# Start of the first FFN up-projection: order of input loads, the first accumulated products, and engine placement of the early copies and splits

A Trainium2 kernel in Tile, reviewed for correctness before it was run.

## The reference

~~~python
import jax, jax.numpy as jnp
from jax import lax
import numpy as np
D_MODEL = 1024
BATCH = 1
SEQ = 1024
DEPTH = 1
HEAD_DIM = 64
HEADS_PER_GROUP = 4
DILATED_GROUPS = ((128, 1), (512, 4), (2048, 16))
N_GROUPS = len(DILATED_GROUPS)
N_ATTN_HEADS = N_GROUPS * HEADS_PER_GROUP
ATTN_WIDTH = N_ATTN_HEADS * HEAD_DIM
ATTN_OUT_WIDTH = HEADS_PER_GROUP * HEAD_DIM
ROT_DIM = HEAD_DIM // 4
ROPE_THETA = 500000.0
BLOCK = 128
POOL_WINDOWS = (2, 4, 8, 16)
POOL_GROUP_WIDTH = 128
POOL_WIDTH = len(POOL_WINDOWS) * POOL_GROUP_WIDTH
N_BRANCHES = 2
IN_WIDTH = 3 * ATTN_WIDTH + POOL_WIDTH + N_BRANCHES * D_MODEL
D_FF = 2816
RMS_EPS = 1e-6
kernel_name = "hybrid_dilated_attn_pool_macaron_block"
def rms_norm(x, g):
    xf = x.astype(jnp.float32)
    y = xf * lax.rsqrt(jnp.mean(xf * xf, axis=-1, keepdims=True) + RMS_EPS)
    return (y * g.astype(jnp.float32)).astype(x.dtype)
def swiglu(x, w1, w3, w2):
    return (jax.nn.silu(x @ w1) * (x @ w3)) @ w2
def rope_tables(seq):
    pos = jnp.arange(seq, dtype=jnp.float32)
    inv = ROPE_THETA ** (-jnp.arange(0, ROT_DIM, 2, dtype=jnp.float32) / ROT_DIM)
    ang = pos[:, None] * inv[None, :]
    return jnp.cos(ang), jnp.sin(ang)
def apply_partial_rope(x, cos, sin):
    xf = x.astype(jnp.float32)
    half = ROT_DIM // 2
    x1, x2 = xf[..., :half], xf[..., half:ROT_DIM]
    c, s = cos[None, :, None, :], sin[None, :, None, :]
    out = jnp.concatenate([x1 * c - x2 * s, x2 * c + x1 * s, xf[..., ROT_DIM:]], axis=-1)
    return out.astype(x.dtype)
def dilated_window_attention(q, k, v, window, dilation):
    B, S, H, Dh = q.shape
    r = dilation
    L = S // r
    n_back = window // r
    nb = -(-L // BLOCK)
    Lp = nb * BLOCK
    def to_blocks(t):
        t = t.reshape(B, L, r, H, Dh).transpose(0, 2, 1, 3, 4)
        t = jnp.pad(t, ((0, 0), (0, 0), (0, Lp - L), (0, 0), (0, 0)))
        return t.reshape(B, r, nb, BLOCK, H, Dh)
    def band(t):
        prev = jnp.pad(t[:, :, :-1], ((0, 0), (0, 0), (1, 0), (0, 0), (0, 0), (0, 0)))
        return jnp.concatenate([prev, t], axis=3)
    qb = to_blocks(q)
    kk = band(to_blocks(k))
    vv = band(to_blocks(v))
    s = jnp.einsum('brnqhd,brnkhd->brnhqk', qb, kk).astype(jnp.float32) * (Dh ** -0.5)
    qi = jnp.arange(BLOCK)[:, None]
    kj = jnp.arange(2 * BLOCK)[None, :]
    dist = qi + BLOCK - kj
    key_pos = (jnp.arange(nb)[:, None, None] - 1) * BLOCK + kj[None]
    allowed = (dist >= 0)[None] & (dist <= n_back)[None] & (key_pos >= 0)
    s = jnp.where(allowed[None, None, :, None], s, -jnp.inf)
    m = jnp.max(s, axis=-1, keepdims=True)
    p = jnp.exp(s - m)
    l = jnp.sum(p, axis=-1, keepdims=True)
    o = jnp.einsum('brnhqk,brnkhd->brnqhd', p, vv.astype(jnp.float32)) / jnp.swapaxes(l, 3, 4)
    lse = (m + jnp.log(l))[..., 0]
    o = o.reshape(B, r, Lp, H, Dh)[:, :, :L].transpose(0, 2, 1, 3, 4).reshape(B, S, H, Dh)
    lse = lse.transpose(0, 1, 2, 4, 3).reshape(B, r, Lp, H)[:, :, :L].transpose(0, 2, 1, 3).reshape(B, S, H)
    return o, lse
def dilated_mixture_attention(q, k, v):
    B, S = q.shape[:2]
    cos, sin = rope_tables(S)
    q = apply_partial_rope(q, cos, sin)
    k = apply_partial_rope(k, cos, sin)
    outs, lses = [], []
    for g, (window, dilation) in enumerate(DILATED_GROUPS):
        hs = slice(g * HEADS_PER_GROUP, (g + 1) * HEADS_PER_GROUP)
        o, lse = dilated_window_attention(q[:, :, hs], k[:, :, hs], v[:, :, hs], window, dilation)
        outs.append(o)
        lses.append(lse)
    alpha = jax.nn.softmax(jnp.stack(lses, axis=0), axis=0)
    o = jnp.sum(alpha[..., None] * jnp.stack(outs, axis=0), axis=0)
    return o.reshape(B, S, ATTN_OUT_WIDTH).astype(v.dtype)
def multiscale_pool(p, w_pool, pool_scale):
    B, S, C = p.shape
    pf = p.astype(jnp.float32)
    cs0 = jnp.concatenate([jnp.zeros((B, 1, C), jnp.float32), jnp.cumsum(pf, axis=1)], axis=1)
    outs = []
    for gi, win in enumerate(POOL_WINDOWS):
        cs = slice(gi * POOL_GROUP_WIDTH, (gi + 1) * POOL_GROUP_WIDTH)
        c = cs0[..., cs]
        lagged = jnp.pad(c[:, :S - win + 1], ((0, 0), (win - 1, 0), (0, 0)))
        cnt = jnp.minimum(jnp.arange(1, S + 1), win).astype(jnp.float32)[None, :, None]
        outs.append((c[:, 1:] - lagged) / cnt - pf[..., cs])
    d = jnp.stack(outs, axis=2).astype(p.dtype)
    y = jnp.einsum('bsgc,gcd->bsgd', d, w_pool).reshape(B, S, C)
    return y * pool_scale
def setup_inputs(seed: int = 0) -> dict:
    key = jax.random.key(seed)
    ks = jax.random.split(key, 20)
    f32 = jnp.float32
    def nrm(k, shape, fan_in):
        return jax.random.normal(k, shape, f32) * (fan_in ** -0.5)
    def gain(k, shape):
        return 1.0 + 0.02 * jax.random.normal(k, shape, f32)
    L = DEPTH
    return {
        "x": jax.random.normal(ks[0], (BATCH, SEQ, D_MODEL), f32),
        "ffn1_norm": gain(ks[1], (L, D_MODEL)),
        "ffn1_w1": nrm(ks[2], (L, D_MODEL, D_FF), D_MODEL),
        "ffn1_w3": nrm(ks[3], (L, D_MODEL, D_FF), D_MODEL),
        "ffn1_w2": nrm(ks[4], (L, D_FF, D_MODEL), D_FF),
        "mix_norm": gain(ks[5], (L, D_MODEL)),
        "w_in": nrm(ks[6], (L, D_MODEL, IN_WIDTH), D_MODEL),
        "w_branch_attn": nrm(ks[7], (L, ATTN_OUT_WIDTH, D_MODEL), ATTN_OUT_WIDTH),
        "w_branch_pool": nrm(ks[8], (L, POOL_WIDTH, D_MODEL), POOL_WIDTH),
        "pool_w": nrm(ks[9], (L, len(POOL_WINDOWS), POOL_GROUP_WIDTH, POOL_GROUP_WIDTH), POOL_GROUP_WIDTH),
        "pool_scale": gain(ks[10], (L, POOL_WIDTH)),
        "w_out": nrm(ks[11], (L, D_MODEL, D_MODEL), D_MODEL),
        "ffn2_norm": gain(ks[12], (L, D_MODEL)),
        "ffn2_w1": nrm(ks[13], (L, D_MODEL, D_FF), D_MODEL),
        "ffn2_w3": nrm(ks[14], (L, D_MODEL, D_FF), D_MODEL),
        "ffn2_w2": nrm(ks[15], (L, D_FF, D_MODEL), D_FF),
        "final_norm": gain(ks[16], (D_MODEL,)),
    }
def reference(x, ffn1_norm, ffn1_w1, ffn1_w3, ffn1_w2, mix_norm, w_in, w_branch_attn, w_branch_pool,
              pool_w, pool_scale, w_out, ffn2_norm, ffn2_w1, ffn2_w3, ffn2_w2, final_norm):
    B, S, D = x.shape
    h = x
    for l in range(DEPTH):
        h = h + 0.5 * swiglu(rms_norm(h, ffn1_norm[l]), ffn1_w1[l], ffn1_w3[l], ffn1_w2[l])
        u = rms_norm(h, mix_norm[l])
        proj = u @ w_in[l]
        o = 0
        q = proj[..., o:o + ATTN_WIDTH].reshape(B, S, N_ATTN_HEADS, HEAD_DIM); o += ATTN_WIDTH
        k = proj[..., o:o + ATTN_WIDTH].reshape(B, S, N_ATTN_HEADS, HEAD_DIM); o += ATTN_WIDTH
        v = proj[..., o:o + ATTN_WIDTH].reshape(B, S, N_ATTN_HEADS, HEAD_DIM); o += ATTN_WIDTH
        pz = proj[..., o:o + POOL_WIDTH]; o += POOL_WIDTH
        gates = jax.nn.sigmoid(proj[..., o:o + N_BRANCHES * D_MODEL].reshape(B, S, N_BRANCHES, D_MODEL))
        y_attn = dilated_mixture_attention(q, k, v) @ w_branch_attn[l]
        y_pool = multiscale_pool(pz, pool_w[l], pool_scale[l]) @ w_branch_pool[l]
        merged = gates[:, :, 0] * y_attn + gates[:, :, 1] * y_pool
        h = h + merged @ w_out[l]
        h = h + 0.5 * swiglu(rms_norm(h, ffn2_norm[l]), ffn2_w1[l], ffn2_w3[l], ffn2_w2[l])
    return rms_norm(h, final_norm)
_drawn_inputs = setup_inputs
def setup_inputs(seed=0):
    import zlib
    import numpy as np
    out = dict(_drawn_inputs(seed))
    spreads = {}
    factors = {'ffn1_norm': 6.117,
     'mix_norm': 5.766,
     'pool_scale': 17.093,
     'ffn2_norm': 24.269,
     'final_norm': 8.19}
    for name, (base, spread) in spreads.items():
        noise = np.random.default_rng([zlib.crc32(name.encode()), seed]).standard_normal(out[name].shape)
        drawn = base * np.exp(spread * noise) if base else spread * noise
        out[name] = __import__('jax').numpy.asarray(drawn.astype(out[name].dtype))
    for name, factor in factors.items():
        out[name] = (out[name] * factor).astype(out[name].dtype)
    return out
~~~

## The kernel before

This version passed the check below.

Parts that the change does not touch are left out, as marked.

~~~python
import math
from contextlib import ExitStack
import numpy as np
import concourse.bass as bass
import concourse.tile as tile
from concourse import mybir
from concourse._compat import with_exitstack
F32 = mybir.dt.float32
F32R = mybir.dt.float32r
AF = mybir.ActivationFunctionType
OP = mybir.AluOpType
AX = mybir.AxisListType
P = 128
S = 1024
D = 1024
NT = S // P
KT = D // P
DFF = 2816
NFT = DFF // P
EPS = 1e-6
HALF = 512
HD = 64
SC = HD ** -0.5
GROUPS = 3
HPAIRS = 2
POOL_WINDOWS = (2, 4, 8, 16)
NEG = -1.0e30
RAW_BUFS = 7
TMP_BUFS = 3
# ... lines 30 to 36 left out
class Stream:
# ... lines 38 to 46 left out
    def load(self):
        while self.n_loaded < self.end and self.room():
# ... lines 49 to 51 left out
            t = self.pool.tile([P, 1024], F32, tag="raw", bufs=RAW_BUFS, name=f"raw{j}") if not place else place[0](f"raw{j}")
# ... lines 53 to 72 left out
NPAIR = NFT // 2
PAIRS = [slice(j, min(j + 2, NPAIR)) for j in range(0, NPAIR, 2)]
APART = (13, 14, 22, 23, 37, 38)
# ... lines 76 to 78 left out
DOWN = [
# ... lines 80 to 87 left out
MIX = []
# ... lines 89 to 93 left out
AHEAD = 4
def three(hi_lo_l, hi_lo_r):
    lh, ll = hi_lo_l
    rh, rl = hi_lo_r
# ... lines 98 to 127 left out
):
    nc = tc.nc
    ve, ac, gp, pe = nc.vector, nc.scalar, nc.gpsimd, nc.tensor
    def sbuf(name, side="left", bufs=1):
        return tc.tile_pool(name=name, bufs=bufs, side=side, reuse_waits="tile")
# ... lines 133 to 135 left out
    psum = ctx.enter_context(tc.tile_pool(name="psum", bufs=4, space=bass.MemoryType.PSUM))
    dram = ctx.enter_context(tc.tile_pool(name="dram", bufs=1, space=bass.MemoryType.DRAM))
    def bank(tag, name):
        return psum.tile([P, HALF], F32, tag=tag, name=name)
    def tmp(name):
        return keep.tile([P, 1024], F32, tag="tmp", bufs=TMP_BUFS, name=name)
    def row(name):
        return keep.tile([P, 1024], F32, tag="raw", bufs=RAW_BUFS, name=name)
    def h_tile(name):
        return keep.tile([P, D], F32, tag="h", bufs=NT, name=name)
    means = consts.tile([P, NT], F32, name="means")
    roots = consts.tile([P, NT], F32, name="roots")
    less = consts.tile([P, KT], F32, name="less")
    ident = consts.tile([P, P], F32, name="ident")
    ones = consts.tile([P, P], F32, name="ones")
    mhalf = consts.tile([P, 1], F32, name="mhalf")
    halves = {sign: consts.tile([P, NT], F32, name=f"halves{sign}") for sign in (1, -1)}
    fours = consts.tile([P, 4], F32, name="fours")
    consts.tile([P, 8], F32, name="pad")
# ... lines 155 to 157 left out
    h_dram = [[dram.tile([P, D], F32, name=f"h{i}_dram{t}") for t in range(NT)] for i in range(2)]
    def load_gain(src, name):
        t = keep.tile([P, D], F32, tag="gain", bufs=1, name=f"gain_{name}")
# ... lines 161 to 192 left out
    LATE = [([(pool_w, (512,))], None, 512)] + [([(w_ab[d], (768,))], None, 768) for d in range(KT)]
# ... lines 194 to 199 left out
    late_w = [dram.tile([P, 2, late[2]], F32, name=f"late_w{i}") for i, late in enumerate(LATE)]
# ... lines 201 to 210 left out
    def squares(t, out):
        inv[t] = small.tile([P, 2], F32, tag="nst", name=f"nst_{t}")
        ac.activation(out, h[t], AF.Square, accum_out=inv[t][:, 0:1])
    def inverse(t):
        st = inv[t]
        ve.tensor_scalar(st[:, 0:1], st[:, 0:1], 1.0 / D, EPS, op0=OP.mult, op1=OP.add)
        gp.tensor_tensor(st[:, 1:2], st[:, 0:1], mhalf, op=OP.pow)
    def scaled(t, out, gain):
        ve.scalar_tensor_tensor(out, h[t], inv.pop(t)[:, 1:2], gain, op0=OP.mult, op1=OP.mult)
    def norm_rows(t, gain, name, alloc=row):
        y = alloc(f"hn_{name}{t}")
        squares(t, y)
# ... lines 223 to 225 left out
    SUMS = ("t4", "b22", "b11", "t2", "b21", "t3", "t1")
    LOWS, HIGHS = slice(0, HALF), slice(HALF, S)
    def sums_of_x(pool, name, order, **kw):
        return {
            s: tuple(pool.tile([P, 4, HALF], F32R, name=f"x{part}_{s}_{name}", **kw) for part in ("hi", "lo"))
            for s in order
        }
    class Sevens:
# ... lines 234 to 239 left out
        def half_tile(self, tag, n):
            return self.fs.tile([P, HALF], F32, tag=tag, bufs=4, name=f"{tag}_{self.name}{n}")
        def split(self, src, n, eng=None):
            w = self.fw.tile([P, 2, HALF], F32R, tag="wc", bufs=4, name=f"wc_{self.name}{n}")
# ... lines 244 to 255 left out
    ORDER = (1, 6, 2, 7, 5, 4, 3)
    class Quad:
# ... lines 258 to 262 left out
        def get(self):
            r = raws.get()
            self.a += [r[:, :HALF], r[:, HALF:]]
        def operand(self, m, eng=None):
            if m in self.w:
                return
            self.summed(m)
            self.w[m] = self.sv.split(self.src.pop(m), f"{self.n}{m}", eng)
        def summed(self, m, whole=True, eng=ve):
# ... lines 272 to 301 left out
            self.src[m] = src
        def run(self, m, back=True):
            if m not in self.w:
                self.operand(m)
# ... lines 306 to 342 left out
    class Entry:
        def __init__(self, sv, todo, low, more):
            self.sv, self.todo, self.low, self.more = sv, todo, low, more
            self.banks = {}
        def operand(self, i):
            if i < len(self.todo):
                self.todo[i][0].operand(self.todo[i][1], gp)
# ... lines 350 to 353 left out
        def run(self, high, after, first=0):
            X = self.sv.X
# ... lines 356 to 444 left out
    class Pair:
# ... lines 446 to 455 left out
        def fetch_a(self):
            if self.led is not None:
                nc.sync.dma_start(self.place(0, slice(HALF, S)), self.led[0])
        def fetch_b(self):
            if self.led is not None:
# ... lines 461 to 466 left out
        def a(self, m):
            self.a_out(m, self.A.run(m))
        def b(self, m):
            self.b_out(m, self.B.run(m))
        def a_out(self, m, p):
            lows, highs = slice(0, HALF), slice(HALF, S)
            u2 = self.place(0, highs)
            late, self.late = self.late, []
            if m == 1:
                ac.activation(u2, p, AF.Copy)
            elif m == 6:
                ve.tensor_tensor(u2, p, u2, op=OP.add)
# ... lines 479 to 513 left out
        def b_out(self, m, p):
            lows, highs = slice(0, HALF), slice(HALF, S)
            u, j = self.u, self.j
            late, self.late = self.late, []
            if m == 1:
                u[2] = self.u2(f"{j}2")
                ac.activation(u[2], p, AF.Copy)
            elif m == 6:
                ve.tensor_tensor(u[2], p, u[2], op=OP.add)
# ... lines 523 to 550 left out
        def parts(self, place=None, apart=False):
            j, y = self.j, self.y
            lows, highs = slice(0, HALF), slice(HALF, S)
            a11, a21, a12, a22 = (y[0][:, lows], y[0][:, highs], y[1][:, lows], y[1][:, highs])
            def spill(m, src):
# ... lines 556 to 572 left out
    def up(sv, sums, between, name, room, begun):
# ... lines 574 to 578 left out
        with tc.manual_schedule():
# ... lines 580 to 582 left out
            for k, (q, w, m, out) in enumerate(items):
# ... lines 584 to 587 left out
                if k > 0 and before in (1, 5):
                    out(before, res[k - 1])
                ahead[k + 2][0].operand(ahead[k + 2][1])
                res.append(w.run(m))
                if w is q.A and m == last:
                    if n + 1 < whole:
# ... lines 594 to 616 left out
        for j in range(whole, NPAIR - 1):
# ... lines 618 to 624 left out
            if j == NPAIR - 2:
                end = Pair(sv, NPAIR - 1, sums)
                for m in ORDER[:2]:
                    end.A.operand(m)
            for m in q.order[-2:]:
                q.b(m)
# ... lines 631 to 633 left out
        with tc.manual_schedule():
# ... lines 635 to 637 left out
            for k, (w, m, out) in enumerate(items):
                if k + 2 < n:
                    items[k + 2][0].operand(items[k + 2][1])
                if k == 7:
                    d.load(0, tmp)
# ... lines 643 to 645 left out
                if k == n - 2:
                    raws.back(2)
                    d.sums_w(1)
                res.append(w.run(m, k < n - 1))
                if k == n - 1:
                    d.dp = room()
# ... lines 652 to 658 left out
    def spilled(name):
        return [
            [dram.tile([P, js.stop - js.start, HALF], F32, name=f"gs_{name}{m}_{js.start}") for js in PAIRS]
            for m in range(7)
        ]
    class Down:
        def __init__(self, name, sums, half_tile, pair):
            self.name, self.sums, self.half_tile = name, sums, half_tile
            self.parts = pair.parts(self.place)
            self.steps = [(m, s) for m in range(len(DOWN)) for s in range(len(PAIRS))]
            self.held, self.g, self.ops, self.banks = {}, {}, {}, {}
            self.n_lo = 0
            self.last_shared = len(self.steps) - (2 if name == "f1" else len(PAIRS))
            self.right, self.apart = {}, set()
            self.halves = None
            downs.append(self)
            raws.places = 0
        def size(self, i):
            js = PAIRS[self.steps[i][1]]
            return js.stop - js.start
        def place(self, name):
            return self.dp.tile([P, 1024], F32, tag="sum", bufs=1, name=name)
        def spare_g(self, name):
            return self.dp.tile([P, 1024], F32, tag="g", bufs=2, name=name)
        def load(self, i, alloc=None):
            alloc = alloc or (tmp if i > 3 else self.spare_g)
            m, s = self.steps[i]
            g = alloc(f"g_{self.name}{i}").rearrange("p (a c) -> p a c", a=2)[:, :self.size(i)]
            nc.sync.dma_start(g, self.sums[DOWN[m].left][s])
            self.g[i] = g
        def split(self, side, srcs, n):
            hi, lo = (
                self.dp.tile([P, 2, HALF], F32R, tag=f"{side}{part}", bufs=3, name=f"{side}{part}_{self.name}{n}")
# ... lines 692 to 696 left out
            for src in srcs:
                n = src.shape[1]
                c = slice(at, at + n)
                ac.activation(hi[:, c], src, AF.Copy)
                for q in range(n if eng is gp else 1):
                    o = slice(q, q + 1) if eng is gp else slice(0, n)
                    d = slice(at + o.start, at + o.stop)
                    eng.tensor_tensor(lo[:, d], src[:, o], hi[:, d].bitcast(F32), op=OP.subtract)
                at += n
            return hi, lo
        def sums_w(self, i):
            m, s = self.steps[i]
            pr = DOWN[m]
            for kn in pr.loads:
# ... lines 711 to 722 left out
        def begin(self, i):
            m, s = self.steps[i]
            if i not in self.right:
                self.sums_w(i)
            w = self.split("b", self.right.pop(i), i)
            drops = [(kn, s) for kn in DOWN[m].drops]
            for kn in drops:
# ... lines 730 to 732 left out
            raws.back(len(drops), len(apart))
            self.ops[i] = (self.split("a", [self.g.pop(i)], i), w)
        def multiply(self, i, t):
            m, s = self.steps[i]
            if m not in self.banks:
                self.banks[m] = [bank(("mm", "acc")[m % 2], f"d_{self.name}{m}_{q}") for q in range(4)]
            (a, w), size = self.ops[i], self.size(i)
            ts = slice(t * P, (t + 1) * P)
            for j in range(size):
                first, last = s == 0 and j == 0, s == len(PAIRS) - 1 and j == size - 1
                for q, (l, r) in enumerate(three(tuple(v[:, j, ts] for v in a), tuple(v[:, j, :] for v in w))):
                    pe.matmul(self.banks[m][t], l, r, start=(first and q == 0), stop=(last and q == 2))
        def add(self, m, t):
            for (th, n), sign in DOWN[m].to:
                hs = h[4 * th + t][:, n * HALF:(n + 1) * HALF]
                by = 0.5 * sign
                if self.halves is not None:
                    by = self.halves[sign][:, 4 * th + t:4 * th + t + 1]
                ve.scalar_tensor_tensor(hs, self.banks[m][t], by, hs, op0=OP.mult, op1=OP.add)
        def run(self, pool, after, tick=None):
            def half_tile(tag, n):
                return pool.tile([P, HALF], F32, tag=tag, bufs=4, name=f"{tag}_{self.name}{n}")
            self.half_tile = half_tile
            n = len(self.steps)
            done = []
            for i, (m, s) in enumerate(self.steps):
                if i < n - 2:
                    for t in range(4):
# ... lines 761 to 770 left out
                if done:
                    self.add(*done[0])
                    after(*done.pop(0))
                if s == len(PAIRS) - 1:
                    done = [(m, t) for t in range(4)]
                self.ops.pop(i - 1, None)
                if m == len(DOWN) - 1 and tick is None:
                    raws.depth = max(3, len(PAIRS) + 1 - s)
# ... lines 779 to 789 left out
                if tick is not None:
                    tick(i)
    gain1 = consts.tile([P, KT], F32, name="gain1")
    warm = consts.tile([P, 1], F32, name="warm")
    cnt = consts.tile([P, 4, 16], F32, name="cnt")
    psc = consts.tile([P, 4], F32, name="psc")
    nc.scalar.dma_start(gain1, ffn1_norm)
    nc.scalar.dma_start(ident, c_ident)
    ac.activation(warm, mhalf, AF.Silu)
    scope = ExitStack()
    X = sums_of_x(scope.enter_context(sbuf("x1")), "f1", SUMS[:5])
    h += [None] * NT
    turned_x = {(th, kk): h_tile(f"x_t{th}{kk}") for th, kk in
                ((1, 2), (1, 3), (1, 0), (1, 1), (0, 0), (0, 1), (0, 2), (0, 3))}
    u2_last = h_tile("u2_last")
    norm = keep.tile([P, S], F32, tag="gain", bufs=1, name="norm_ffn1")
    LED = (4, 5)
    led_dram = [dram.tile([P, HALF], F32, name=f"led{q}") for q in range(4)]
    rstack = ExitStack()
    row_pool = rstack.enter_context(sbuf("rows_x"))
    rows_of_x = [row_pool.tile([P, D], F32, name=f"row_x{t}") for t in range(NT)]
    led_in = []
    def xt(th, k):
        return turned_x[th, k // 2].rearrange("p (k c) -> p k c", k=2)[:, k % 2]
    def load_rows(*ts):
        for t in ts:
            nc.sync.dma_start(rows_of_x[t], x[t * P:(t + 1) * P, :])
    def more(depth):
        raws.depth = depth
        raws.load()
    def load_all():
        def features(th, kk):
            nc.sync.dma_start(turned_x[th, kk].rearrange("p (k c) -> p k c", k=2), x_t[th, kk])
        def weight(j, c):
            if j not in raws.tiles:
                raws.tiles[j] = row(f"raw{j}")
                raws.n_loaded += 1
            nc.sync.dma_start(raws.tiles[j][:, c], raws.pieces[j][0][:, c])
        def led_weight(q):
            led_in.append(sv1.half_tile("s", f"led{q}"))
            nc.sync.dma_start(led_in[q], (w1a, w3a)[q % 2][2 * LED[q // 2]][:, LOWS])
        features(0, 0)
        weight(0, LOWS)
        weight(1, LOWS)
        features(0, 1)
        weight(2, LOWS)
        weight(3, LOWS)
        features(0, 2)
        led_weight(0)
        features(0, 3)
        led_weight(1)
        features(1, 2)
        features(1, 0)
        led_weight(2)
        led_weight(3)
        features(1, 3)
        features(1, 1)
        load_rows(0, 1)
        weight(0, HIGHS)
        load_rows(2, 3)
        for j in (1, 2, 3):
            weight(j, HIGHS)
        more(6)
        load_rows(4, 5, 6, 7)
    def pre_run(sv, todo, first, low):
        return Entry(sv, [(*((q.A, m, q.a_out), (q.B, m, q.b_out))[k],) for q, m in todo for k in range(2)], low,
                     lambda n, part=0: first.A.summed(6, part > 1, gp) if part else first.A.operand((6, 7, 5, 4)[n], gp))
    def begin_up1():
        load_all()
        sv1.norm = norm
        idle = bank("mm", "idle")
        for _ in range(13):
            pe.matmul(idle[:, :P], ones, ones, start=True, stop=True)
        ve.memset(fours, -0.5)
        ve.tensor_scalar(less, gain1, -1.0, None, op0=OP.mult)
        pairs = [Pair(sv1, j, sums, True, (lambda n: u2_last[:, :HALF]) if j == 2 else None) for j in range(3)]
        quads = [q for p in pairs for q in (p.A, p.B)]
        outs = [f for p in pairs for f in (p.a_out, p.b_out)]
        def gain(k):
            return gain1[:, k:k + 1]
        def part(what, k, n):
            return X[what][n][:, k % 4]
        def high(what, k, src, by=None, eng=ac):
            if eng is ac:
                ac.activation(part(what, k, 0), src, AF.Copy, **({} if by is None else {"scale": by}))
            else:
                ve.tensor_scalar(part(what, k, 0), src, by, None, op0=OP.mult)
        def low(what, k, src, by=None, eng=ve):
            hi, lo = part(what, k, 0).bitcast(F32), part(what, k, 1)
            if by is None:
# ... lines 880 to 882 left out
        def first_sum(k):
            ve.tensor_tensor(xt(1, k), xt(1, k), xt(0, k), op=OP.subtract)
        def scaled_b22(k):
            ac.activation(xt(1, k + 4), xt(1, k + 4), AF.Copy, scale=gain(k + 4))
        t2 = {}
        def second_sum(k):
            t2[k] = bank("acc", f"x_t2_{k}")
            ve.scalar_tensor_tensor(t2[k], xt(1, k), less[:, k:k + 1], xt(1, k + 4), op0=OP.mult, op1=OP.add)
        def third_sum(k):
            ve.scalar_tensor_tensor(xt(0, k), xt(0, k), less[:, k:k + 1], t2[k], op0=OP.mult, op1=OP.add)
        def fourth_sum(k):
            ve.scalar_tensor_tensor(xt(0, k + 4), xt(0, k + 4), less[:, k + 4:k + 5], t2[k],
                                    op0=OP.mult, op1=OP.add)
        def led_high(q):
            led_w[q] = fp.tile([P, 2, HALF], F32R, tag="wc", bufs=4, name=f"wc_led{q}")
            ac.activation(led_w[q][:, 0], led_in[q], AF.Copy)
            gp.tensor_tensor(led_w[q][:, 1], led_in[q], led_w[q][:, 0].bitcast(F32), op=OP.subtract)
        def led_run(q):
            led_p[q] = bank("acc", f"u_led{q}")
            sv1.product(led_p[q], led_w.pop(q), "b11")
        def led_out(q):
            ac.activation(led_in[q], led_p.pop(q), AF.Copy)
            nc.sync.dma_start(led_dram[q], led_in[q])
            sv1.led.setdefault(LED[q // 2], [None, None])[q % 2] = led_dram[q]
        led_w, led_p = {}, {}
        def squares_of_x(t):
            ac.activation(rows_of_x[t], rows_of_x[t], AF.Square, accum_out=means[:, t:t + 1])
        def inverses(b):
            c = slice(4 * b, 4 * b + 4)
            ve.tensor_scalar(means[:, c], means[:, c], 1.0 / D, EPS, op0=OP.mult, op1=OP.add)
            gp.tensor_tensor(roots[:, c], means[:, c], fours, op=OP.pow)
        def spread(b, p=None):
            p = p or bank("acc", f"norm{b}")
            for k in range(4):
                t = 4 * b + k
                pe.transpose(p[:, k * P:(k + 1) * P], roots[:, t:t + 1].to_broadcast([P, P]), ident)
            return p
        def spread_copy(b, p):
            ac.activation(norm[:, (LOWS, HIGHS)[b]], p, AF.Copy)
        def half_roots(b):
            for sign in (1, -1):
                c = slice(4 * b, 4 * b + 4)
                ve.tensor_scalar(halves[sign][:, c], roots[:, c], 0.5 * sign, None, op0=OP.mult)
        def operand(n, m):
            quads[n].operand(m, gp)
        banks = {}
        def run(n, m):
            banks[n] = quads[n].run(m)
        def out(n, m):
            outs[n](m, banks[n])
            pairs[n // 2].functions()
        first = {}
        def split_high(n, c):
            if n not in first:
                quads[n].get()
                first[n] = fp.tile([P, 2, HALF], F32R, tag="wc", bufs=4, name=f"wc_first{n}")
            ac.activation(first[n][:, 0, c], quads[n].a[0][:, c], AF.Copy)
        def split_low(n, c):
            w = first[n]
            gp.tensor_tensor(w[:, 1, c], quads[n].a[0][:, c], w[:, 0, c].bitcast(F32), op=OP.subtract)
        def run_first(n, ks, terms):
            if n not in banks:
                banks[n] = quads[n].bank["x"] = bank("mm", f"u_first{n}")
            w, (hi, lo) = first[n], X["b11"]
            for i in terms:
                for k in ks:
                    r = slice(k * P, (k + 1) * P)
                    a, b = three((w[:, 0, r], w[:, 1, r]), (hi[:, k, :], lo[:, k, :]))[i]
                    pe.matmul(banks[n], a, b, start=(k == 0 and i == 0), stop=(k == 3 and i == terms[-1]))
        FRONT, BACK = slice(0, 2 * P), slice(2 * P, HALF)
        high("b11", 0, xt(0, 0), gain(0))
        high("b11", 1, xt(0, 1), gain(1), ve)
        split_high(0, FRONT)
        split_high(0, BACK)
        split_low(0, FRONT)
        low("b11", 0, xt(0, 0), gain(0))
        low("b11", 1, xt(0, 1), gain(1))
        split_low(0, BACK)
        split_high(1, FRONT)
        split_low(1, FRONT)
        split_high(1, BACK)
        split_low(1, BACK)
        run_first(0, (0, 1), (0, 1, 2))
        run_first(1, (0, 1), (0, 1, 2))
        def high_b21(k):
            high("b21", k, xt(0, k), gain(k))
        def low_b21(k):
            low("b21", k, xt(0, k), gain(k))
        def high_b22(k):
            high("b22", k, xt(1, k + 4))
        def low_b22(k):
            low("b22", k, xt(1, k + 4))
        def sums_of(k):
            second_sum(k)
            third_sum(k)
            fourth_sum(k)
        for k in (2, 3):
            high("b11", k, xt(0, k), gain(k))
        for k in (2, 3):
            low("b11", k, xt(0, k), gain(k))
        run_first(0, (2, 3), (0, 2, 1))
        run_first(1, (2, 3), (0, 2, 1))
        operand(2, 1)
        operand(3, 1)
        high_b21(4)
        low_b21(4)
        out(0, 1)
        high_b21(5)
        led_high(0)
        low_b21(5)
        run(2, 1)
        out(1, 1)
        high_b21(6)
        led_high(1)
        high_b21(7)
        low_b21(6)
        low_b21(7)
        run(3, 1)
        for k in (0, 1):
            scaled_b22(k)
        out(2, 1)
        led_high(2)
        for k in (0, 1):
            high_b22(k)
            first_sum(k)
        led_run(0)
        out(3, 1)
        led_high(3)
        for k in (2, 3):
            scaled_b22(k)
            high_b22(k)
            first_sum(k)
        led_run(1)
        for k in (0, 1):
            low_b22(k)
        squares_of_x(0)
        squares_of_x(1)
        operand(0, 2)
        led_out(0)
        for k in (2, 3):
            low_b22(k)
        squares_of_x(2)
        led_run(2)
        squares_of_x(3)
        led_out(1)
        operand(1, 2)
        led_run(3)
        sums_of(0)
        inverses(0)
        high("t2", 0, t2[0])
        sums_of(1)
        high("t2", 1, t2[1])
        for k in (0, 1):
            low("t2", k, t2[k])
        led_out(2)
        operand(2, 2)
        run(0, 2)
        led_out(3)
        operand(3, 2)
        operand(4, 1)
        norm_p = bank("acc", "norm0")
        sums_of(2)
        high("t2", 2, t2[2])
        half_roots(0)
        run(1, 2)
        p = spread(0, norm_p)
        spread_copy(0, p)
        out(0, 2)
        low("t2", 2, t2[2])
        sums_of(3)
        squares_of_x(4)
        operand(5, 1)
        high("t2", 3, t2[3])
        low("t2", 3, t2[3])
        squares_of_x(5)
        run(2, 2)
        out(1, 2)
        squares_of_x(6)
# ... lines 1061 to 1063 left out
        out(2, 2)
        operand(4, 2)
        more(8)
        run(3, 2)
        quads[0].summed(6)
        inverses(1)
        for k in (0, 1):
            high("t3", k, xt(0, k))
            low("t3", k, xt(0, k))
        out(3, 2)
        operand(5, 2)
        run(4, 1)
        out(4, 1)
        for k in (2, 3):
            high("t3", k, xt(0, k))
            low("t3", k, xt(0, k))
        operand(0, 6)
        run(5, 1)
        out(5, 1)
        for k in (0, 1):
            high("t1", k, xt(1, k), gain(k))
            low("t1", k, xt(1, k), gain(k))
        half_roots(1)
        run(4, 2)
        p = spread(1)
        operand(0, 7)
        spread_copy(1, p)
        out(4, 2)
        for k in (2, 3):
            high("t1", k, xt(1, k), gain(k))
            low("t1", k, xt(1, k), gain(k))
        run(5, 2)
        for k in range(4):
            high("t4", k, xt(0, k + 4))
            low("t4", k, xt(0, k + 4))
        out(5, 2)
        return pairs
    sums = spilled("f1")
# ... lines 1102 to 1105 left out
    def room1():
        scope.close()
        X_mix.update(sums_of_x(xstack.enter_context(sbuf("xa")), "mix", ("b21", "b11")))
        return down_room("f1")
    def load_residual():
# ... lines 1111 to 1125 left out
    qk_dram = [dram.tile([2, 2, HD, S], F32, name=f"qk{u}") for u in range(HPAIRS * GROUPS)]
    table_dram = dram.tile([2 * GROUPS, P, P], F32, name="table")
    v_dram = [dram.tile([P, 2, S], F32, name=f"v{u}") for u in range(HPAIRS * GROUPS)]
    pool_dram = [dram.tile([P, 2, S], F32, name=f"pool{g}") for g in range(4)]
    gate_dram = [dram.tile([P, 2, S], F32, name=f"gate{d}") for d in range(KT)]
# ... lines 1131 to 1142 left out
    class Mix:
# ... lines 1144 to 1149 left out
        def place(self, row_, half):
            while len(self.y) <= row_:
                n = f"y_m{self.q}_{len(self.y)}"
                early = self.q < 2 and not self.y
                self.y.append(fm.tile([P, S], F32, tag="y", bufs=2, name=n) if early else h_tile(n))
            return by_tiles(self.order, self.y[row_], half)
        def out(self, m, p):
            p = from_bank(self.order, p)
            gate = self.kind == "gate"
            if m == 1:
                ac.activation(self.place(0, 1), p, AF.Copy)
            elif m == 6:
                u2 = self.place(0, 1)
                ve.tensor_tensor(u2, p, u2, op=OP.add)
            elif m == 2:
                ac.activation(self.place(0, 0), p, AF.Sigmoid if gate else AF.Copy)
            elif m == 7:
                ve.tensor_tensor(self.place(1, 0), p, self.place(0, 1), op=OP.add)
# ... lines 1168 to 1216 left out
        def turn(self):
            yield 1
            for hp in range(HPAIRS):
                u = hp * GROUPS + self.g
                parts = [keep.tile([P, S], F32R, tag="h", bufs=NT, name=f"v{u}_{part}") for part in range(2)]
                for b in range(2):
                    p = bank("acc", f"tv{u}_{b}")
                    for k in range(4):
                        c = (4 * b + k) * P
                        pe.transpose(p[:, k * P:(k + 1) * P], self.y[hp][:, c:c + P], ident)
                    hi, lo = (v[:, b * HALF:(b + 1) * HALF] for v in parts)
                    ac.activation(hi, p, AF.Copy)
                    ve.tensor_tensor(lo, p, hi.bitcast(F32), op=OP.subtract)
                    yield 1
# ... lines 1231 to 1233 left out
        def window(self):
            yield 1
            for a in range(2):
# ... lines 1237 to 1248 left out
                st = small.tile([P, 16], F32, tag="pst", name=f"pst{g}")
# ... lines 1250 to 1255 left out
                for c in (LOWS, HIGHS):
                    ac.activation(hi[:, c], src[:, c], AF.Copy)
                    ve.tensor_tensor(lo[:, c], src[:, c], hi[:, c].bitcast(F32), op=OP.subtract)
                    yield 1
                w_parts = tuple(pool_w_in[0][:, n, g * P:(g + 1) * P] for n in range(2))
                ps = []
                for c in (LOWS, HIGHS):
                    p = bank("acc", f"pm{g}_{len(ps)}")
                    for q, (l, r) in enumerate(three(w_parts, (hi[:, c], lo[:, c]))):
                        pe.matmul(p, l, r, start=(q == 0), stop=(q == 2))
                    ps.append(p)
                    ac.activation(hi[:, c], p, AF.Identity, scale=psc[:, g:g + 1])
# ... lines 1268 to 1274 left out
    def load_pool_w():
        pool_w_in.append(fm.tile([P, 2, HALF], F32R, tag="y", bufs=2, name="pool_w"))
        nc.sync.dma_start(pool_w_in[0].bitcast(F32), late_w[0])
    tables = {}
    def load_table(g):
        tables[g] = keep.tile([P, 4, 2, P], F32, tag="gain", bufs=1, name=f"table{g}_in")
# ... lines 1281 to 1284 left out
    def split_late(i):
# ... lines 1286 to 1290 left out
        if op is None:
            hi = keep.tile([P, 1024], F32R, tag="tmp", bufs=TMP_BUFS, name=f"late_hi{i}")[:, :n]
# ... lines 1293 to 1298 left out
        for c in range(0, n, HALF):
            c = slice(c, min(c + HALF, n))
            ac.activation(hi[:, c], w[:, c], AF.Copy)
            gp.tensor_tensor(lo[:, c], w[:, c], hi[:, c].bitcast(F32), op=OP.subtract)
            yield 1
# ... lines 1304 to 1314 left out
    def split_ring(u, n):
        hi, lo, y = ring[u][n // 2]
        c = (LOWS, HIGHS)[n % 2]
        ac.activation(hi[:, c], y[:, c], AF.Copy)
        gp.tensor_tensor(lo[:, c], y[:, c], hi[:, c].bitcast(F32), op=OP.subtract)
    def first_ring():
        load_ring(0, lambda dt, n: keep.tile([P, S], dt, tag="h", bufs=NT, name=n))
# ... lines 1322 to 1325 left out
    def part_tile(name):
        return keep.tile([P, S], F32R, tag="h", bufs=NT, name=name)
    def row_part(name):
        return keep.tile([P, S], F32R, tag="raw", bufs=RAW_BUFS, name=name)
# ... lines 1330 to 1351 left out
    def mix_operand(k, part=0):
        if k < len(items):
# ... lines 1354 to 1358 left out
            else:
                mixes[q].quad.operand(m, None if k > 3 else gp)
    entry = Entry(svm, [(q.quad, m, q.out) for j in (0, 2) for m in (1, 2) for q in mixes[j:j + 2]], h[:4],
                  mix_operand)
    with sbuf("steps1", "right") as pool:
        rows_y = {}
        def own_row(n):
            return pool.tile([P, D], F32, tag="row", bufs=3, name=n)
# ... lines 1367 to 1374 left out
        def make_tables(tag):
            tab = own_row("table")[:, :768]
            for c, n in ((0, 4), (4, 2)):
                p = bank(tag, f"table_{c}")
                for j in range(n):
                    pe.transpose(p[:, j * P:(j + 1) * P], given[1][:, (c + j) * P:(c + j + 1) * P], ident)
                ac.activation(tab[:, c * P:(c + n) * P], p[:, :n * P], AF.Copy)
            nc.sync.dma_start(table_dram.rearrange("b m p -> m b p"), tab.rearrange("p (b c) -> p b c", c=P))
        def rows_first(t, tag):
            rs = [Rows(X_mix, "b11", h[t][:, LOWS], t, tag), Rows(X_mix, "b21", h[t][:, HIGHS], t, tag)]
            for r in rs:
                r.lower()
# ... lines 1387 to 1401 left out
        tasks = {
# ... lines 1403 to 1411 left out
            37: [(rows_first, 3, "acc")],
            39: [(entry.operand, 0), (entry.operand, 1)],
        }
        def tick(i):
# ... lines 1416 to 1418 left out
        with tc.manual_schedule():
            down.run(pool, after1, tick)
    dstack.close()
    X_mix.update(sums_of_x(xstack.enter_context(sbuf("xt")), "mix", ("t2",)))
    X_mix.update(sums_of_x(mstack.enter_context(sbuf("xb")), "mix", ("b22", "t3", "t1", "t4")))
    def high_mix(t, part):
# ... lines 1425 to 1434 left out
    with tc.manual_schedule():
        entry.run(high_mix, after_mix)
        later, results = [], {}
        load_table(0)
        for k in range(len(items) + 4):
            if k - 1 in results and items[k - 1][1] in (1, 5):
                mixes[items[k - 1][0]].out(items[k - 1][1], results.pop(k - 1))
            mix_operand(k + 2)
            if k + 3 < len(items) and items[k + 3][1] in (7, 4):
# ... lines 1444 to 1464 left out
            if k == 7 * 12:
                tables.clear()
                mask = keep.tile([P, 384], F32, tag="gain", bufs=1, name="mask")
# ... lines 1468 to 1493 left out
    def w_o_tile(i):
        w_o_parts[i] = wo_pools[i // 2 % 2].tile([P, 2, 2, HALF], F32R, tag="wo", bufs=2, name=f"w_o{i}")
# ... lines 1496 to 1529 left out
    N = len(slots)
    uses = [hp * GROUPS + g for hp, g, i in slots if i == 0]
    def ring_tile(dt, name):
        return rings.tile([P, S], dt, tag="ring", bufs=4, name=name)
# ... lines 1534 to 1543 left out
    stats = [att_small.tile([P, GROUPS, NT, 4], F32, name=f"stats{hp}") for hp in range(HPAIRS)]
    own_stats = {}
    st_dram = [[dram.tile([S, 4], F32, name=f"st{hp}_{g}") for g in range(GROUPS)] for hp in range(HPAIRS)]
# ... lines 1547 to 1560 left out
    def make_factors(hp, eng):
        st = stats[hp]
        m, l = st[:, :, :, 0:2], st[:, :, :, 2:4]
        top = att_small.tile([P, 1, NT, 2], F32, name=f"top{hp}")
        w = att_small.tile([P, GROUPS, NT, 2], F32, name=f"w{hp}")
        f = att_small.tile([P, GROUPS, NT, 2], F32, name=f"f{hp}")
# ... lines 1567 to 1578 left out
        f_of[hp] = sums_o.tile([P, GROUPS, NT * 2, HD], F32, tag="f", bufs=1, name=f"f_of{hp}")
# ... lines 1580 to 1597 left out
    T = {}
# ... lines 1599 to 1612 left out
    def masked(s):
# ... lines 1614 to 1620 left out
        else:
            if i == 0:
                own_stats[hp, g] = att_small.tile([P, NT, 4], F32, name=f"own_stats{hp}_{g}")
            st = own_stats[hp, g][:, i if g == 2 else i % 2 * 4 + i // 2, :]
        e = ep.tile([P, 4 * P], F32, tag="e", bufs=4, name=f"e{s}")
# ... lines 1626 to 1655 left out
    def split_p(q):
        tiles, n = pair(q)
        hi = a2.tile([P, 2 * HALF], F32R, tag="ehi", name=f"ehi{q}")
        lo = a2.tile([P, 2 * HALF], F32R, tag="elo", name=f"elo{q}")
# ... lines 1660 to 1685 left out
    def gather(q):
# ... lines 1687 to 1689 left out
        if i == 0:
            own[hp, g] = sums_o.tile([P, S], F32, tag="o", bufs=HPAIRS * GROUPS, name=f"o{hp}_{g}")
# ... lines 1692 to 1716 left out
    by_pool = [dram.tile([P, S], F32, name=f"by_pool{d}") for d in range(KT)]
# ... lines 1718 to 1761 left out
    MERGE_AHEAD = 5
    EVENS, ODDS = range(0, KT, 2), range(1, KT, 2)
# ... lines 1764 to 1772 left out
    def merge(k):
# ... lines 1774 to 1786 left out
        if (half, d % 2) not in merged:
            merged[half, d % 2] = late["merged"].tile([P, 4, HALF], F32, name=f"merged{half}_{d % 2}")
# ... lines 1789 to 1911 left out
    LEFT = {
# ... lines 1913 to 1915 left out
    STEPS = 2 * len(DOWN)
    ops, banks = {}, {}
    def scratch(n):
        return op.tile([P, D], F32, tag="sum", bufs=2, name=n)
# ... lines 1920 to 1929 left out
    def o_parts(i):
        return tuple(op.tile([P, 2, HALF], F32R, tag=f"a{part}", bufs=3, name=f"o_{part}{i}") for part in ("hi", "lo"))
# ... lines 1932 to 2100 left out
    def own_row(n):
        return pool.tile([P, D], F32, tag="row", bufs=2, name=n)
    ends = {}
    def low_half(t):
        y, st = h_tile(f"n4_{t}"), small.tile([P, 4], F32, tag="nlast", name=f"nst_last{t}")
# ... lines 2106 to 2212 left out
_ORDER = [
# ... lines 2214 to 2217 left out
def kernel(**inputs):
# ... lines 2219 to 2223 left out
    for name in _ORDER:
        v = np.ascontiguousarray(given[name])
        arrays[f"in_{name}_dram"] = v
        args.append(nc.dram_tensor(f"in_{name}_dram", v.shape, mybir.dt.from_np(v.dtype), kind="ExternalInput").ap())
    args.append(nc.dram_tensor("out_0_dram", (S, D), F32, kind="ExternalOutput").ap())
# ... lines 2229 to 2233 left out
~~~

## The change

The change shortens the head of the kernel, where TensorE waits for the first features and weights. The first feature tiles are loaded in halves, the gain is queued right behind the first half, and the identity moves to a later place on the sync queue. The first two products now advance one contraction tile at a time, so matmuls can start as soon as one tile is split. Several evacuations, splits and sums are moved in program order, and two of the early copies go to VectorE, so that ScalarE and GpSimd do not hold up TensorE.

~~~diff
--- before.py
+++ after.py
@@ -792,10 +792,8 @@
     gain1 = consts.tile([P, KT], F32, name="gain1")
     warm = consts.tile([P, 1], F32, name="warm")
     cnt = consts.tile([P, 4, 16], F32, name="cnt")
     psc = consts.tile([P, 4], F32, name="psc")
-    nc.scalar.dma_start(gain1, ffn1_norm)
-    nc.scalar.dma_start(ident, c_ident)
     ac.activation(warm, mhalf, AF.Silu)
     scope = ExitStack()
     X = sums_of_x(scope.enter_context(sbuf("x1")), "f1", SUMS[:5])
     h += [None] * NT
@@ -819,26 +817,31 @@
         raws.load()
     def load_all():
         def features(th, kk):
             nc.sync.dma_start(turned_x[th, kk].rearrange("p (k c) -> p k c", k=2), x_t[th, kk])
+        def half_of_features(k):
+            nc.sync.dma_start(xt(0, k), x_t[0, k // 2][:, k % 2])
         def weight(j, c):
             if j not in raws.tiles:
                 raws.tiles[j] = row(f"raw{j}")
                 raws.n_loaded += 1
             nc.sync.dma_start(raws.tiles[j][:, c], raws.pieces[j][0][:, c])
         def led_weight(q):
             led_in.append(sv1.half_tile("s", f"led{q}"))
             nc.sync.dma_start(led_in[q], (w1a, w3a)[q % 2][2 * LED[q // 2]][:, LOWS])
-        features(0, 0)
+        half_of_features(0)
+        nc.sync.dma_start(gain1, ffn1_norm)
         weight(0, LOWS)
+        half_of_features(1)
         weight(1, LOWS)
-        features(0, 1)
+        half_of_features(2)
+        half_of_features(3)
         weight(2, LOWS)
         weight(3, LOWS)
+        led_weight(0)
         features(0, 2)
-        led_weight(0)
+        led_weight(1)
         features(0, 3)
-        led_weight(1)
         features(1, 2)
         features(1, 0)
         led_weight(2)
         led_weight(3)
@@ -846,8 +849,9 @@
         features(1, 1)
         load_rows(0, 1)
         weight(0, HIGHS)
         load_rows(2, 3)
+        nc.sync.dma_start(ident, c_ident)
         for j in (1, 2, 3):
             weight(j, HIGHS)
         more(6)
         load_rows(4, 5, 6, 7)
@@ -857,12 +861,11 @@
     def begin_up1():
         load_all()
         sv1.norm = norm
         idle = bank("mm", "idle")
-        for _ in range(13):
+        for _ in range(10):
             pe.matmul(idle[:, :P], ones, ones, start=True, stop=True)
         ve.memset(fours, -0.5)
-        ve.tensor_scalar(less, gain1, -1.0, None, op0=OP.mult)
         pairs = [Pair(sv1, j, sums, True, (lambda n: u2_last[:, :HALF]) if j == 2 else None) for j in range(3)]
         quads = [q for p in pairs for q in (p.A, p.B)]
         outs = [f for p in pairs for f in (p.a_out, p.b_out)]
         def gain(k):
@@ -899,10 +902,13 @@
             gp.tensor_tensor(led_w[q][:, 1], led_in[q], led_w[q][:, 0].bitcast(F32), op=OP.subtract)
         def led_run(q):
             led_p[q] = bank("acc", f"u_led{q}")
             sv1.product(led_p[q], led_w.pop(q), "b11")
-        def led_out(q):
-            ac.activation(led_in[q], led_p.pop(q), AF.Copy)
+        def led_out(q, eng=ac):
+            if eng is ac:
+                ac.activation(led_in[q], led_p.pop(q), AF.Copy)
+            else:
+                ve.tensor_copy(led_in[q], led_p.pop(q))
             nc.sync.dma_start(led_dram[q], led_in[q])
             sv1.led.setdefault(LED[q // 2], [None, None])[q % 2] = led_dram[q]
         led_w, led_p = {}, {}
         def squares_of_x(t):
@@ -939,32 +945,39 @@
             ac.activation(first[n][:, 0, c], quads[n].a[0][:, c], AF.Copy)
         def split_low(n, c):
             w = first[n]
             gp.tensor_tensor(w[:, 1, c], quads[n].a[0][:, c], w[:, 0, c].bitcast(F32), op=OP.subtract)
-        def run_first(n, ks, terms):
+        FRONT, BACK = slice(0, 2 * P), slice(2 * P, HALF)
+        BOTH, OTHER = (0, 2), (1,)
+        steps = {n: 0 for n in (0, 1)}
+        def run_first(n, k, terms):
             if n not in banks:
                 banks[n] = quads[n].bank["x"] = bank("mm", f"u_first{n}")
             w, (hi, lo) = first[n], X["b11"]
+            r = slice(k * P, (k + 1) * P)
             for i in terms:
-                for k in ks:
-                    r = slice(k * P, (k + 1) * P)
-                    a, b = three((w[:, 0, r], w[:, 1, r]), (hi[:, k, :], lo[:, k, :]))[i]
-                    pe.matmul(banks[n], a, b, start=(k == 0 and i == 0), stop=(k == 3 and i == terms[-1]))
-        FRONT, BACK = slice(0, 2 * P), slice(2 * P, HALF)
+                a, b = three((w[:, 0, r], w[:, 1, r]), (hi[:, k, :], lo[:, k, :]))[i]
+                steps[n] += 1
+                pe.matmul(banks[n], a, b, start=(steps[n] == 1), stop=(steps[n] == 12))
         high("b11", 0, xt(0, 0), gain(0))
-        high("b11", 1, xt(0, 1), gain(1), ve)
         split_high(0, FRONT)
+        low("b11", 0, xt(0, 0), gain(0))
+        split_low(0, FRONT)
         split_high(0, BACK)
-        split_low(0, FRONT)
-        low("b11", 0, xt(0, 0), gain(0))
+        high("b11", 1, xt(0, 1), gain(1))
         low("b11", 1, xt(0, 1), gain(1))
         split_low(0, BACK)
         split_high(1, FRONT)
         split_low(1, FRONT)
         split_high(1, BACK)
         split_low(1, BACK)
-        run_first(0, (0, 1), (0, 1, 2))
-        run_first(1, (0, 1), (0, 1, 2))
+        run_first(0, 0, (0, 1, 2))
+        run_first(0, 1, BOTH)
+        run_first(1, 0, (0, 1, 2))
+        run_first(1, 1, BOTH)
+        run_first(0, 1, OTHER)
+        run_first(1, 1, OTHER)
+        ve.tensor_scalar(less, gain1, -1.0, None, op0=OP.mult)
         def high_b21(k):
             high("b21", k, xt(0, k), gain(k))
         def low_b21(k):
             low("b21", k, xt(0, k), gain(k))
@@ -977,24 +990,24 @@
             third_sum(k)
             fourth_sum(k)
         for k in (2, 3):
             high("b11", k, xt(0, k), gain(k))
-        for k in (2, 3):
             low("b11", k, xt(0, k), gain(k))
-        run_first(0, (2, 3), (0, 2, 1))
-        run_first(1, (2, 3), (0, 2, 1))
+            for terms in (BOTH, OTHER):
+                for n in (0, 1):
+                    run_first(n, k, terms)
         operand(2, 1)
         operand(3, 1)
+        led_high(0)
+        out(0, 1)
         high_b21(4)
         low_b21(4)
-        out(0, 1)
         high_b21(5)
-        led_high(0)
         low_b21(5)
         run(2, 1)
         out(1, 1)
+        led_high(1)
         high_b21(6)
-        led_high(1)
         high_b21(7)
         low_b21(6)
         low_b21(7)
         run(3, 1)
@@ -1017,37 +1030,37 @@
             low_b22(k)
         squares_of_x(0)
         squares_of_x(1)
         operand(0, 2)
-        led_out(0)
         for k in (2, 3):
             low_b22(k)
+        led_out(0, ve)
+        led_out(1, ve)
         squares_of_x(2)
         led_run(2)
+        operand(1, 2)
         squares_of_x(3)
-        led_out(1)
-        operand(1, 2)
         led_run(3)
         sums_of(0)
         inverses(0)
         high("t2", 0, t2[0])
         sums_of(1)
+        led_out(2)
         high("t2", 1, t2[1])
         for k in (0, 1):
             low("t2", k, t2[k])
-        led_out(2)
         operand(2, 2)
         run(0, 2)
         led_out(3)
         operand(3, 2)
         operand(4, 1)
         norm_p = bank("acc", "norm0")
         sums_of(2)
-        high("t2", 2, t2[2])
         half_roots(0)
         run(1, 2)
         p = spread(0, norm_p)
         spread_copy(0, p)
+        high("t2", 2, t2[2])
         out(0, 2)
         low("t2", 2, t2[2])
         sums_of(3)
         squares_of_x(4)
@@ -1066,33 +1079,33 @@
         more(8)
         run(3, 2)
         quads[0].summed(6)
         inverses(1)
+        out(3, 2)
+        run(4, 1)
+        out(4, 1)
         for k in (0, 1):
             high("t3", k, xt(0, k))
             low("t3", k, xt(0, k))
-        out(3, 2)
         operand(5, 2)
-        run(4, 1)
-        out(4, 1)
+        run(5, 1)
         for k in (2, 3):
             high("t3", k, xt(0, k))
             low("t3", k, xt(0, k))
+        out(5, 1)
         operand(0, 6)
-        run(5, 1)
-        out(5, 1)
         for k in (0, 1):
             high("t1", k, xt(1, k), gain(k))
             low("t1", k, xt(1, k), gain(k))
         half_roots(1)
         run(4, 2)
         p = spread(1)
-        operand(0, 7)
         spread_copy(1, p)
-        out(4, 2)
         for k in (2, 3):
             high("t1", k, xt(1, k), gain(k))
             low("t1", k, xt(1, k), gain(k))
+        operand(0, 7)
+        out(4, 2)
         run(5, 2)
         for k in range(4):
             high("t4", k, xt(0, k + 4))
             low("t4", k, xt(0, k + 4))
~~~

## The check

The check is the build for the chip, then a run in the instruction-level simulator with its race detector on. The run must end, and the outputs must be finite and agree with the reference within bounds. The ways it can end:

A. it passes
B. a data race: two accesses to the same memory (SBUF, PSUM or DRAM) that nothing orders, a PSUM bank conflict among them
C. a semaphore race: a wait that different increments can meet, or an increment or clear that is not ordered with a wait and can change what the wait sees
D. deadlock or hang: instructions wait on each other for ever, whether the build finds the cycle, the simulator stops, or the run times out
E. NaN or inf turns up in an output or on the way
F. wrong values: finite, but they differ from the reference by more than the check allows
G. a read of memory that was never written or still holds another tile's data, or an access out of bounds
H. the build refuses the kernel: no space, an operand or instruction that the hardware rules do not allow, or a check of the builder such as low-precision accumulation
I. the chip stops the program with an error

## The review, before the run

**Accumulation in `run_first`.** The old flags came from `k` and `i`; the new ones come from `steps[n]`.
- For n=0 the counts run 3 (k=0), 5 and 6 (k=1, BOTH then OTHER), 8 and 9 (k=2), 11 and 12 (k=3). The sequence for n=1 is the same.
- `start` falls only on k=0, i=0 and `stop` only on the twelfth matmul. Every (k, i) pair occurs once.
- The two groups interleave but own separate banks. By the PSUM page of the Trainium skill, a starting matmul clears written-bits only in its own bank, so neither group disturbs the other.
- `out(0, 1)` and `out(1, 1)` come after step 12.

**Loads.**
- `half_of_features(0..3)` covers both halves of `turned_x[0, 0]` and `turned_x[0, 1]`. The remaining `features` calls cover the other six tiles.
- The old destination was rearranged to `p k c`, so `x_t[th, kk]` is [P, 2, 512] and `[:, k % 2]` gives [P, 512], matching `xt(0, k)`.
- Half-tile DMAs into one tile were already used by `weight(j, LOWS)` and `weight(j, HIGHS)`.
- `led_in` is still appended in order 0 to 3. The first-write order of the `h` and `raw` tags is unchanged.

**`gain1`, `ident`, `less`.** `gain1` is queued in `load_all()`, before `high("b11", 0, ...)` reads it. `ident` is first needed by `spread(0, norm_p)`, long after its DMA. `less` is written before the first `second_sum`. Tile orders each read after its write.

**`wc` slots (4).** The new order of first writes is first0, first1, (2,1), (3,1), led0, led1, led2, led3, (0,2), (1,2), (2,2), (3,2), (4,1), (5,1), (4,2), (5,2), (0,6), (0,7). Each tile needs the one four places earlier to be finished:
- led0 and led1 follow the whole of `run_first`.
- led2 follows `run(2, 1)`, and led3 follows `run(3, 1)`.
- (0,2) follows `led_run(0)`, and (1,2) follows `led_run(1)`.
- (2,2) and (3,2) follow `led_run(2)` and `led_run(3)`.
- (4,1) follows `run(0, 2)`, (5,1) follows `run(1, 2)`, and (4,2) follows `run(2, 2)`.
- (5,2) follows `run(3, 2)`, (0,6) follows `run(4, 1)`, and (0,7) follows `run(5, 1)`.

No wait points forward in program order.

**`acc` banks (4).** The order is led0 to led3, t2_0, t2_1, t2_2, norm0, t2_3, norm1. t2_0 and t2_1 need `led_out(0, ve)` and `led_out(1, ve)`, which now both stand before `led_run(2)`. t2_2 needs `led_out(2)`, now moved earlier, and norm0 needs `led_out(3)`. t2_3 needs `low("t2", 0, ...)`. All precede. The delayed `high("t2", 2, ...)` still precedes `low("t2", 2, ...)`.

**`mm` banks (4).** q3 takes over from the idle bank. q4 needs `out(0, 2)` and q5 needs `out(1, 2)`. Both hold after `run(4, 1)` and `out(4, 1)` move up.

**`led_out` on VectorE.** It reads fp32 PSUM and writes fp32 SBUF, which is legal. Its write follows both `led_high` readers of `led_in[q]`, and the DMA follows the write. No user of the `s` tag moved ahead of the release it needs.

**Operand readiness.** `run(0, 2)` still follows all high and low parts of b21. t3, t1 and t4 are complete before `begin_up1` returns. `spread_copy` still precedes `out(0, 2)` and `out(4, 2)`.

**Least trust: `out(4, 1)` moved ahead of the t3 splits.** Those splits hold `turned_x[0, 0]` and `turned_x[0, 1]`, and all eight `h` slots start full. `u2_last` is first written at `out(5, 1)`, which still follows every t3 split. `turned_x[1, 2]` and `turned_x[1, 3]` are also dead after `sums_of(3)`.

**Numerics.** Only the order of summation changes, and the b11 high part for k=1 moves to ScalarE, as k=0 already did.

Chances: A 90%, B 1.5%, C 0.5%, D 3.5%, E 0.5%, F 1.5%, G 1%, H 1%, I 0.5%.

Forecast: A

## The result

The version passed the check. It also gave the right result on a Trainium2 chip.

## Which parts matter

Each of these was run through the same check:

- the change without its part at lines 796 to 840 (from `nc.scalar.dma_start(gain1, ffn1_norm)`) of the kernel before: passed the check

## Why

The version passed, and the dangerous places are the ones where program order alone decides who gives up a slot or which matmul opens an accumulation.

**The two accumulations in `run_first`.** Each bank now collects twelve matmuls spread over several calls, and the flags come from a counter: `start=(steps[n] == 1), stop=(steps[n] == 12)`.
- For n=0 the count reaches 3 after k=0, 5 after `run_first(0, 1, BOTH)`, 6 after `run_first(0, 1, OTHER)`, 9 after k=2 and 12 after k=3. For n=1 it is the same.
- A start flag set once per call would have cleared the written-bits at the next call, and that call's first product would have overwritten the partial sum: on the chip, finite but wrong values (not run).
- The old stop test, `k == 3 and i == terms[-1]`, would have been true twice under the new split into BOTH and OTHER (not run).
- The two groups alternate but own different tiles, `bank("mm", f"u_first{n}")`. The Trainium skill's PSUM page says a starting matmul clears bits only in its own bank and the quadrants it writes.

**The `acc` banks.** Four banks serve led0 to led3 and then the `t2` sums. After `led_run(3)` all four have been given out. `second_sum(0)` is VectorE work and writes a new `acc` tile, so an earlier bank must be released.
- The lines `led_out(0, ve)` and `led_out(1, ve)` stand ahead of `led_run(2)` and so ahead of `sums_of(0)`.
- Had all four `led_out` copies gone to VectorE behind `sums_of(0)`, the waiter `second_sum(0)` would come first on that engine and the copies that free a bank second. In a fixed order VectorE would wait for itself (not run).
- `led_out(2)` and `led_out(3)` precede `sums_of(2)` and `spread(0, norm_p)`.

**The `wc` slots.** Four slots are shared by the first, led and quad operands. Each new operand follows in code the product that last reads the tile four places earlier. For example, `operand(1, 2)` follows `led_run(1)`, and `operand(0, 7)` still follows `run(5, 1)`.

**Loads.** `half_of_features(k)` writes `xt(0, k)` from `x_t[0, k // 2][:, k % 2]`. The four calls cover exactly what `features(0, 0)` and `features(0, 1)` covered. `gain1` is written in `load_all()` before any `gain(k)` is read. `ident` is written there too, well before `pe.transpose` in `spread` needs it. Tile supplies the waits from these accesses. Moving either DMA below its first reader in code would have removed the write the reader depends on (not run).

**`led_in` reused as output.** `ve.tensor_copy(led_in[q], led_p.pop(q))` overwrites a tile that `led_high(q)` reads on ScalarE and GpSimd. Those reads come earlier in code, and `led_run(q)` depends on their results. The DMA that follows reads the new data.

**What the runs settle.** The change without lines 796 to 840 also passed, so the split feature loads and the new place of `gain1` are not what the rest relies on. By line number, the added `nc.sync.dma_start(ident, c_ident)` lies outside that part, so that run says nothing on loading `ident` late only. The load part alone was not run. How long `Quad` holds its `mm` bank, which tiles `Pair` takes, and whether `self.fw` in `split` is the same pool as `fp`, stand in lines left out; the pass is consistent with the review's account of them but does not prove it.

## On a chip

The version also gave the right result on a Trainium2 chip, so correctness there is shown for that run. What stays open is whether the new order and the cut from 13 to 10 idle matmuls gain time: the Trainium skill's page "TensorE: Matmul & The Clock Gate" says the warm-up window is free-running and varies from run to run, and no timing is shown.

## The review in hindsight

The review forecast A and was right. The deciding step was the slot accounting by first write: "Each tile needs the one four places earlier to be finished", worked through for the fourteen of the eighteen listed `wc` tiles that reuse a slot, and the same for the `acc` banks. It rightly placed `norm0` after t2_2, because the bank is requested before `sums_of(2)` but first written in `spread`. The count of `steps[n]` to 12 closed the wrong-values suspicion.

For its least-trusted place, `out(4, 1)` ahead of the t3 splits, the review rested on `u2_last` being first written at `out(5, 1)`, behind every t3 split, which was sound.

One small gap: it never mentions the idle loop going from 13 to 10. That is harmless, because each idle matmul has `start=True, stop=True` and nothing shown reads `idle`.

## What to carry to other kernels

When matmuls of one accumulation are spread over more calls, recount the start and stop flags over the whole sequence, because a second start in the same bank and quadrants clears the written-bits and its product overwrites the partial sum instead of adding to it. When evacuations change engine or place in a fixed order, list the tiles of each tag by first write and check that a release that frees a slot of the tag (for the `wc` tiles here, that of the tile one full round earlier) stands before the new first write, most of all when both are on the same engine. When a DMA moves later, check that it is still ahead of its first reader in code.
